# A change to a kernel

A Trainium2 kernel in raw Bass. Each change is traced through the code before it is run; then its result is given, and at the end why.

## The inputs

From the reference program:

~~~python
D_MODEL = 1024
BATCH = 1
SEQ = 1024
DEPTH = 1
DEC_BATCH = 8
DEC_SEQ = 16
PAST_LEN = 512
CHUNK = 64
Q_BLOCK = 128
EPS = 1e-6
M_HEAD_DIM = 64
M_INNER = D_MODEL
M_HEADS = M_INNER // M_HEAD_DIM
M_GROUPS = 4
M_HPG = M_HEADS // M_GROUPS
M_STATE = 128
CONV_W = 4
CONV_DIM = M_INNER + 2 * M_GROUPS * M_STATE
SB_HEAD_DIM = 64
SB_HEADS = D_MODEL // SB_HEAD_DIM
SB_WIDTH = SB_HEADS * SB_HEAD_DIM
SB_SCALE = SB_HEAD_DIM ** -0.5
D_FF = -(-8 * D_MODEL // (3 * 256)) * 256
PLE_DIM = 256
OFF_Z = 0
OFF_XBC = OFF_Z + M_INNER
OFF_DT = OFF_XBC + CONV_DIM
OFF_Q = OFF_DT + M_HEADS
OFF_K = OFF_Q + SB_WIDTH
OFF_V = OFF_K + SB_WIDTH
OFF_GA = OFF_V + SB_WIDTH
OFF_GB = OFF_GA + D_MODEL
IN_COLS = OFF_GB + D_MODEL
kernel_name = "ssd_stickbreaking_gated_hybrid_step"
~~~

The reference program's inputs, by name, type and shape:

~~~text
x_prompt: float32 [1, 1024, 1024]
x_sample: float32 [8, 16, 1024]
cache_k: float32 [1, 8, 16, 512, 64]
cache_v: float32 [1, 8, 16, 512, 64]
state_conv: float32 [1, 8, 3, 2048]
state_ssm: float32 [1, 8, 16, 64, 128]
p_prompt: float32 [1, 1, 1024, 256]
p_sample: float32 [1, 8, 16, 256]
norm_mix_g: float32 [1, 1024]
w_in: float32 [1, 1024, 8208]
conv_w: float32 [1, 4, 2048]
conv_b: float32 [1, 2048]
dt_bias: float32 [1, 16]
a_log: float32 [1, 16]
d_skip: float32 [1, 16]
mnorm_g: float32 [1, 1024]
w_a: float32 [1, 1024, 1024]
w_b: float32 [1, 1024, 1024]
w_out: float32 [1, 1024, 1024]
norm_ffn_g: float32 [1, 1024]
w_gate: float32 [1, 1024, 2816]
w_up: float32 [1, 1024, 2816]
w_down: float32 [1, 2816, 1024]
norm_ple_g: float32 [1, 1024]
w_ple_gate: float32 [1, 1024, 1024]
w_ple: float32 [1, 256, 1024]
final_norm_g: float32 [1024]
~~~

## The kernel

This version passes the check below. Parts that the changes do not touch are left out, as marked.

~~~python
import numpy as np
from collections import namedtuple
from contextlib import ExitStack
import concourse.bass as bass
from concourse import mybir
from concourse.alu_op_type import AluOpType as ALU
F32 = mybir.dt.float32
F32R = mybir.dt.float32r
BF16 = mybir.dt.bfloat16
ACT = mybir.ActivationFunctionType
ds = bass.ds
D, SEQ, NB, TD, PAST = 1024, 1024, 8, 16, 512
EPS = 1e-6
NEG = -1e30
P = 128
KT = D // P
ROWS = SEQ + NB * TD
RT = ROWS // P
RBN = 384
NRB = ROWS // RBN
PT = SEQ // P
HD, NH, NG, HPG, NS = 64, 16, 4, 4, 128
# ... lines 23 to 28 left out
OFF_DT = OFF_XBC + XBC
OFF_Q = OFF_DT + NH
# ... lines 31 to 36 left out
HEAD = 4
START, DMA_HEAD = 1, 16
V_MIX, V_CW, V_CB, V_MN, V_FFN, V_PLE, V_ALL = 0, 8, 72, 88, 96, 104, 112
# ... lines 40 to 57 left out
def turn_columns(u):
    kind, t, h, s0, n, first = UNITS[u][:6]
    end = SEQ
    if not first:
# ... lines 62 to 65 left out
class WeightStream:
    def __init__(self, S):
        self.S = S
    def load(self, sp, u0, per, i, src):
        S = self.S
        sp.wait_ge(S.lo_done, HEAD + u0 - 1 + i * per)
        dst = S.raw[u0 % 2][:, 0:src.shape[1] * src.shape[2]].rearrange("p (k c) -> p k c", k=src.shape[1])
        sp.dma_start(dst, src).then_inc(S.raw_in[u0 % 2], 16)
    def split_hi(self, act, u0, per, i, last_block, cols=D, home=None):
        S = self.S
        hi = S.w_hi[u0 % 2][:, 0:cols] if home is None else home[0]
        act.wait_ge(S.raw_in[u0 % 2], (u0 // 2 + 1) * 16 + i * (per // 2 * 16))
        if last_block is not None:
            act.wait_ge(S.acc_done, last_block)
        act.activation(hi, S.raw[u0 % 2][:, 0:cols], ACT.Copy).then_inc(S.hi_done, 1)
    def split_lo(self, dve, u0, per, i, last_block, cols=D, home=None):
        S = self.S
        hi, lo = (S.w_hi[u0 % 2][:, 0:cols], S.w_lo[u0 % 2][:, 0:cols]) if home is None else home
        dve.wait_ge(S.hi_done, HEAD + u0 + 1 + i * per)
        if last_block is not None:
            dve.wait_ge(S.acc_done, last_block)
        dve.tensor_tensor(lo, S.raw[u0 % 2][:, 0:cols], hi.bitcast(F32), ALU.subtract).then_inc(S.lo_done, 1)
def product_block(S, pe, slot, acc, rhs, rb, ready, free, kts=KT, more=None, before=None):
    if ready is not None:
        pe.wait_ge(S.lo_done, ready)
    pe.wait_ge(*free)
    hi = S.w_hi[slot][:, 0:kts * P].rearrange("p (k c) -> p k c", k=kts)
    lo = S.w_lo[slot][:, 0:kts * P].rearrange("p (k c) -> p k c", k=kts)
# ... lines 94 to 96 left out
    for k in range(kts):
        if before is not None:
            before(k)
        for w, a in ((hi, a_hi), (hi, a_lo), (lo, a_hi)):
            last = pe.matmul(acc[:, 0:RBN], w[:, k, :], a[:, k, rows],
                             start=(n == 0), stop=(n == 3 * kts - 1 and more is None))
            n += 1
# ... lines 104 to 109 stand in the diff
    dve.tensor_tensor(t, var, out, ALU.mult).then_inc(sem, 1)
    dve.wait_ge(sem, base + 2)
    dve.tensor_tensor(t, t, out, ALU.mult).then_inc(sem, 1)
    dve.wait_ge(sem, base + 3)
# ... lines 114 to 117 left out
def stage_prologue(nc, S, A, first_tiles):
    with ExitStack() as ctx:
        def sb(name, shape, dt=F32):
            return ctx.enter_context(nc.sbuf_tensor(name, shape, dt))
# ... lines 122 to 124 left out
        gain = sb("mix_gain", [P, D])
        vec_rows = sb("vec_rows", [V_ALL, P])
        mean_sq = sb("mean_sq", [P, RT])
# ... lines 128 to 137 stand in the diff
        groups = ((0, 2), (2, 5), (5, RT))
        with nc.Block() as block:
            @block.sync
            def _(sp):
                def rows_in(r):
                    src = A.x_prompt[0, r * P:(r + 1) * P, :] if r < PT else A.x_sample.rearrange("b t d -> (b t) d")
                    sp.dma_start(x_rows[r][:, :], src).then_inc(x_in[r], 16)
# ... lines 145 to 152 stand in the diff
                    n = v.shape[0] // P
                    sp.dma_start(vec_rows[at:at + n, :], v.rearrange("(k p) -> k p", p=P)).then_inc(vec_in, 16)
                sp.dma_start(vec_rows[V_CW:V_CB, :],
# ... lines 156 to 165 stand in the diff
                def link(ins):
                    count[0] += 1
                    ins.then_inc(made, 1)
# ... lines 169 to 174 left out
                fill(S.ident[:, :], 0.0)
                sel(S.ident[:, :], S.ident[:, :], ALU.not_equal, 1.0, 0, [[-1, P]], 1)
# ... lines 177 to 186 left out
                link(pool.tensor_copy(S.ident_b[:, :], S.ident[:, :]))
# ... lines 188 to 199 left out
            def _(act):
                act.nop().then_inc(S.hi_done, HEAD)
                act.nop().then_inc(S.acc_read_a, HEAD)
# ... lines 203 to 215 left out
                def high(r):
                    act.wait_ge(x_t, r + 1)
                    act.activation(S.R0_hi[:, :, r * P:(r + 1) * P], pt[r % 3][:, :, :], ACT.Copy).then_inc(hi_ev, 1)
# ... lines 219 to 224 left out
                for r, later in enumerate(((5,), (6, 7), (8,))):
                    high(r)
                    for m in later:
                        square(m)
# ... lines 229 to 235 stand in the diff
                for s in (S.lo_done, S.acc_read_v, S.tp_drained, S.p_done, S.dve_steps.sem):
                    dve.nop().then_inc(s, HEAD)
                dve.wait_ge(gain_in, 16)
# ... lines 239 to 246 left out
                def low(r):
                    dve.wait_ge(hi_ev, r + 1)
                    cols = slice(r * P, (r + 1) * P)
                    dve.tensor_tensor(S.R0_lo[:, :, cols], pt[r % 3][:, :, :],
                                      S.R0_hi[:, :, cols].bitcast(F32), ALU.subtract).then_inc(lo_ev, 1)
                for g, (r0, r1) in enumerate(groups):
                    factors(g)
                    for r in range(r0, r1):
                        dve.scalar_tensor_tensor(x_rows[r][:, :], x_rows[r][:, :], rstd[:, r:r + 1],
# ... lines 256 to 276 stand in the diff
                        pe.wait_ge(lo_ev, r - 2)
# ... lines 278 to 285 stand in the diff
    for t in range(PT):
        n = (t + 1) * P
        top = max(0, n - n % 512 if n % 512 else n - 512)
        out.append(("p", t, top, n - top, True, top == 0))
# ... lines 290 to 294 left out
DU = double_units()
ND = len(DU)
def units_of(d):
# ... lines 298 to 300 left out
    _, t, s0, n, first, final = DU[d]
    return [("p", t, h, s0, n, first, final) for h in range(2)]
UNITS = [u for d in range(ND) for u in units_of(d)]
# ... lines 304 to 310 left out
TURN_AT = {d + LAG + 1: j for j, d in enumerate(S_AT)}
# ... lines 312 to 332 left out
def block_slot(last, m):
    return next(n for n, at in enumerate(FILL[last]) if any(x[0] == m and x[2] == KT for x in at))
# ... lines 335 to 354 left out
        if last and s in DT_AT:
# ... lines 356 to 364 left out
TP_PAIRS = len(KV) + NTP * (NH // 2 - 1) + len(TP[True])
STAGE_OF = (1, 0, 1, 0, 1, 0, None, None, None, 0, 1, 0)
class Turn:
    def __init__(self, i, par, last=False):
        self.i, self.par, self.last = i, par, last
    def tp(self, ev):
        return HEAD + len(KV) + NTP * self.i + TP[self.last].index(ev) + 1
    def bank_free(self, ev):
# ... lines 373 to 379 stand in the diff
        def sb(name, shape, dt=F32):
            return ctx.enter_context(nc.sbuf_tensor(name, shape, dt))
        sem = S.sem
        q_hi, q_lo = sb("q_hi", [P, ROWS], F32R), sb("q_lo", [P, ROWS], F32R)
# ... lines 384 to 396 left out
        kc_t = sb("k_cache_t", [P, 4, PAST])
        o_t = sb("o_t", [P, ROWS])
        o_s = sb("o_sample", [P, P])
# ... lines 400 to 406 stand in the diff
        kc_in, vc_in, o_stored = [sem(f"kc_in{n}") for n in range(4)], sem("vc_in"), sem("o_st")
        kv_stored = [sem(f"kv_st{n}") for n in range(2)]
        gate_stored = [sem(f"gt_st{n}") for n in range(3)]
        raw, mag, rate = [kv_out[0][:, :, :].rearrange("p r c -> p (r c)")[:, a:b]
                          for a, b in ((0, RT * NH), (RT * NH, 2 * RT * NH), (2 * RT * NH, 2 * RT * NH + NH))]
        by_head = [v.rearrange("p (r h) -> p r h", h=NH) for v in (raw, mag)]
# ... lines 413 to 435 left out
        def sync(sp):
# ... lines 437 to 462 left out
            def store_gate(t, rb):
                sp.wait_ge(S.acc_read_a, b_end(t.i, (3 if t.last else 6) + rb))
                sp.dma_start(S.d_gate_a[ds(t.i, 1), :, rb * RBN:(rb + 1) * RBN].rearrange("a p n -> (a p) n"),
                             gate[rb % 2][:, :]).then_inc(gate_stored[rb], 16)
            def weight(t, j):
                if t.last:
                    src = next_tiles[4 + j]
                elif isinstance(t.i, int):
                    src = next_tiles[j]
# ... lines 472 to 477 stand in the diff
                for m in range(3):
                    if j < 2:
                        store_rows(0, 3 * j + m, pre_tp(KV[3 * j + m]))
                S.W.load(sp, u0 + 4 + j, 4, 0, tiles(p, n))
# ... lines 482 to 504 left out
        def tensor(pe):
            def product(block, tile, m, k0, k1):
                a, slot, rb = acc[block % 2], (u0 + tile) % 2, m % 3
                hi, lo = [w[slot][:, :].rearrange("p (k c) -> p k c", k=KT) for w in (S.w_hi, S.w_lo)]
                rows = slice(rb * RBN, (rb + 1) * RBN)
                for k in range(k0, k1):
                    for n, (w, x) in enumerate(((hi, S.R0_hi), (hi, S.R0_lo), (lo, S.R0_hi))):
                        last = pe.matmul(a[:, 0:RBN], w[:, k, :], x[:, k, rows],
                                         start=(k == 0 and n == 0), stop=(k == KT - 1 and n == 2))
                if k1 == KT:
                    last.then_inc(S.acc_done, 1)
            def fill(t, slot):
                for m, k0, k1 in FILL[t.last][slot]:
                    if k0 == 0:
                        pe.wait_ge(S.lo_done, HEAD + u0 + PRE_TILES + 4 * t.i + m // 3 + 1)
                        pe.wait_ge(S.acc_read_a, b_end(t.i, m) - 2)
                    product(b0 + PRE_BLOCKS + m, PRE_TILES + m // 3, m, k0, k1)
            def turn_rows(ev, n, staged, free):
                pe.wait_ge(S.acc_read_a, staged)
# ... lines 524 to 527 left out
                for r in range(3):
                    last = pe.transpose(out[:, r * P:(r + 1) * P], src[:, r * P:(r + 1) * P], S.ident[:, :])
                last.then_inc(S.tp_done, 1)
            def rows_of(t, slot):
                for ev in ROWS_AT[t.last][slot]:
# ... lines 533 to 536 left out
            def cache_t(t, b):
                pe.wait_ge(kc_in[b % 4], 128 * t.i + 64 * (b // 4 + 1))
                out = open_tp(t, ("cache", b))
                for s in range(4):
                    last = pe.transpose(out[:, s * P:(s + 1) * P], kc[:, b % 4, s, :, :].rearrange("p h d -> p (h d)"), S.ident[:, :])
                last.then_inc(S.tp_done, 1)
            def scores(t, d):
                pe.wait_ge(S.gg_done, HEAD + NU * t.i + 2 * d)
                if DU[d][0] == "p":
                    _, r, s0, n, first, final = DU[d]
                    if first and r % 3 == 0:
                        pe.wait_ge(packed, 6 * t.i + 3 + r // 3 + 1)
                    cut = s0 + n > r * P
                    for m, (q, k) in enumerate(((q_hi, k_hi), (q_lo, k_hi), (q_hi, k_lo))):
# ... lines 551 to 573 left out
            def transposes(t, d):
                for u in (2 * d, 2 * d + 1):
# ... lines 576 to 579 left out
                    for c in range(n // P):
                        src = w[:, c:PAST:4] if kind == "old" else w[:, c * P:(c + 1) * P]
                        last = pe.transpose(out[:, c * P:(c + 1) * P], src, S.ident[:, :])
                    last.then_inc(S.tp_done, 1)
            def values(t, d):
# ... lines 585 to 588 left out
                if DU[d][0] == "p":
                    _, r, s0, n, first, final = DU[d]
                    if first:
                        pe.wait_ge(S.o_read, HEAD + NO * t.i + o_bank(d))
                    for c in range(n // P):
                        for h, w in enumerate((w0, w1)):
                            last = pe.matmul(o[64 * h:64 * h + 64, 0:P],
                                             v_rows[t.par][:, s0 // P + c, 64 * h:64 * h + 64], w[:, c, :],
                                             start=(first and c == 0), stop=(final and c == n // P - 1))
# ... lines 598 to 608 left out
            def turn_o(t, j):
                pe.wait_ge(S.o_read, HEAD + NO * t.i + O_BANKS.index(("s", j)) + 1)
                out = open_tp(t, ("o", j))
                pe.transpose(out[:, 0:P], o_s[:, :], S.ident[:, :]).then_inc(S.tp_done, 1)
            def dt_rows(t):
                pe.wait_ge(S.acc_read_a, b_end(t.i, 2))
                out = open_tp(t, ("dt", 0))
                for r in range(RT):
                    last = pe.transpose(out[:, 32 * r:32 * r + 32], S.dt_t[0:32, r * P:(r + 1) * P], S.ident[0:32, 0:32])
                last.then_inc(S.tp_done, 1)
            def dt_totals(t):
                pe.wait_ge(dt_dve, 4)
                out = open_tp(t, ("dt", 1))
                n, n0 = PT * NH, RT * NH
# ... lines 623 to 628 left out
                                     S.same_batch[:, 0:P:TD], start=True, stop=True)
                last.then_inc(S.tp_done, 1)
            def pre_rows(m):
# ... lines 632 to 640 stand in the diff
                for s in range(STEPS):
                    if s < ND:
                        scores(t, s)
# ... lines 644 to 657 left out
        def scalar(act):
            def evict_qk(src, buf, kind, rb, par):
# ... lines 660 to 669 left out
                act.activation(buf[:, :], src, ACT.Copy).then_inc(S.acc_read_a, 1)
            def pre_block(m):
                act.wait_ge(S.acc_done, pre_end(m))
                src, buf = acc[(b0 + m) % 2][:, 0:RBN], stage[m % 2]
# ... lines 674 to 678 left out
                if m // 3 == 1:
                    act.activation(buf[:, :], src, ACT.Copy).then_inc(S.acc_read_a, 1)
                else:
                    evict_qk(src, buf, "q" if m >= 6 else "k", m % 3, 0)
            def copy_block(t, m):
                act.wait_ge(S.acc_done, b_end(t.i, m))
                src = acc[(b0 + PRE_BLOCKS + m) % 2][:, 0:RBN]
                kind, rb, n = "kvgq"[m // 3], m % 3, 6 * (t.i + 1)
                if kind == "g":
# ... lines 688 to 693 left out
                    act.activation(gate[rb % 2][:, :], src, ACT.Sigmoid).then_inc(S.acc_read_a, 1)
# ... lines 695 to 705 left out
                if kind == "v":
                    act.activation(buf[:, :], src, ACT.Copy).then_inc(S.acc_read_a, 1)
                else:
                    evict_qk(src, buf, kind, rb, 1 - t.par)
            def last_block(t, m):
# ... lines 711 to 713 left out
                act.wait_ge(S.acc_done, b_end(t.i, m))
                rb = m % 3
                act.activation(S.dt_t[:, rb * RBN:(rb + 1) * RBN], acc[(b0 + PRE_BLOCKS + m) % 2][:, 0:RBN], ACT.Copy)\
                   .then_inc(S.acc_read_a, 1)
            def copy_block_gate(t, rb):
                act.wait_ge(S.acc_done, b_end(t.i, 3 + rb))
# ... lines 720 to 725 left out
                act.activation(gate[rb % 2][:, :], acc[(b0 + PRE_BLOCKS + 3 + rb) % 2][:, 0:RBN], ACT.Sigmoid)\
                   .then_inc(S.acc_read_a, 1)
# ... lines 728 to 786 left out
        def vector(dve):
            def low(buf, kind, rb, par, staged):
                cols = slice(rb * RBN, (rb + 1) * RBN)
                dve.wait_ge(S.acc_read_a, staged)
                hi, lo = (q_hi, q_lo) if kind == "q" else (k_hi[par], k_lo[par])
                dve.tensor_tensor(lo[:, cols], buf[:, :], hi[:, cols].bitcast(F32), ALU.subtract).then_inc(packed, 1)
# ... lines 793 to 830 left out
            def over_tiles(v):
                return v.unsqueeze(1).to_broadcast([P, RT, NH])
            def logits(t):
                dve.wait_ge(S.tp_done, t.tp(("dt", 0)))
                for n, per in enumerate((KV0, KV1)):
                    dve.wait_ge(kv_stored[n], DMA_HEAD + N * per)
                src = tp[TP[t.last].index(("dt", 0)) % 3]
                dve.tensor_tensor(by_head[0], src[:, 0:32 * RT].rearrange("p (r c) -> p r c", c=32)[:, :, 0:NH],
# ... lines 839 to 841 left out
            def step_sizes():
# ... lines 843 to 849 left out
                dve.tensor_copy(S.dt_t[:, 0:D].rearrange("p (h d) -> p h d", h=NH),
                                S.dta[:, PT, :].unsqueeze(2).to_broadcast([P, NH, HD])).then_inc(dt_dve, 1)
            def totals(t):
                n = RT * NH
# ... lines 854 to 864 left out
            def scan(t, u):
                n, first = UNITS[u][4:6]
# ... lines 867 to 869 left out
                if first:
# ... lines 871 to 873 left out
                lf = left[left_of(u)]
                k = keep[u % 2]
                dve.tensor_tensor_scan(rev(lf, c0, c1), rev(k, 0, n), rev(k, 0, n),
                                       lf[:, c1:c1 + 1], ALU.mult, ALU.bypass).then_inc(S.p_done, 1)
# ... lines 878 to 883 stand in the diff
                if 1 <= m <= 6:
                    drain_rows(0, 0, KV[m - 1], tp[(m - 1) % 2], pre_tp(KV[m - 1]))
                if m % 3 == 2:
                    S.W.split_lo(dve, u0 + 2 + m // 3, 4, 0, pre_end(m))
            for t in turns(dve.Fori):
                for s in range(STEPS):
# ... lines 890 to 908 left out
                    for m in BLOCKS_AT[t.last][s]:
                        if not t.last and m // 3 in (0, 3):
                            low(stage[STAGE_OF[m]], "kvgq"[m // 3], m % 3, 1 - t.par, b_end(t.i, m))
                        if m % 3 == 2:
                            S.W.split_lo(dve, u0 + PRE_TILES + 2 + m // 3, 4, t.i, b_end(t.i, m))
# ... lines 914 to 934 left out
def stage_ssd(nc, S, A, b0, ba0, u0, t0, tiles, next_tiles):
    BPI, PER = 24, 8
    HC = HPG * HD
    with ExitStack() as ctx:
        def sb(name, shape, dt=F32):
            return ctx.enter_context(nc.sbuf_tensor(name, shape, dt))
        def bank(name):
            return ctx.enter_context(nc.psum_tensor(name, [P, 512], F32))
# ... lines 943 to 969 left out
        acc = [bank("sacc1"), bank("sacc0")][::-1]
# ... lines 971 to 982 left out
        S.y_stored = y_st
# ... lines 984 to 1055 left out
        def tensor(pe):
# ... lines 1057 to 1059 left out
            def product(i, n):
                product_block(S, pe, (u0 + n // 3) % 2, acc[n % 2], rhs, n % 3,
                              HEAD + u0 + PER * i + n // 3 + 1,
                              (S.acc_read_a, HEAD + ba0 + BPI * i + n - 1))
# ... lines 1064 to 1187 left out
        def scalar(act):
# ... lines 1189 to 1191 left out
            def copy_block(i, n):
                act.wait_ge(S.acc_done, b_end(i, n))
# ... lines 1194 to 1214 left out
                ins.then_inc(S.acc_read_a, 1)
# ... lines 1216 to 1223 left out
            def z_sig(i, q):
                act.wait_ge(silu_done, START + 4 * i + 4)
                act.wait_ge(silu_z, START + 2 * i + q)
                act.wait_ge(S.acc_read_a, a_end(i, 14 + 3 * q))
                act.activation(sg[:, :], zt[:, q, :], ACT.Sigmoid).then_inc(sg_done, 1)
            def gb_sig(i, q):
                act.wait_ge(S.acc_read_a, a_end(i, 20 + 3 * q))
# ... lines 1231 to 1277 left out
        def vector(dve):
# ... lines 1279 to 1299 left out
            def conv(i, m):
                q = SSD_ORDER[m]
                dve.wait_ge(S.acc_read_a, a_end(i, 3 * m + 2))
# ... lines 1303 to 1400 left out
            dve.wait_ge(S.acc_done, b_end(0, 0))
# ... lines 1402 to 1471 left out
def tools(nc, S, ctx, tag):
    def sb(name, shape, dt=F32):
        return ctx.enter_context(nc.sbuf_tensor(f"{tag}_{name}", shape, dt))
    def bank(name):
        return ctx.enter_context(nc.psum_tensor(f"{tag}_{name}", [P, 512], F32))
    def sem(name):
        return S.sem(f"{tag}_{name}")
    return sb, bank, sem
# ... lines 1480 to 1495 left out
def stage_attention_out(nc, S, A, ctx, b0, bv0, u0, tiles, next_tiles):
    sb, bank, sem = tools(nc, S, ctx, "a")
# ... lines 1498 to 1501 left out
    acc = S.bank[0:6]
# ... lines 1503 to 1505 left out
    hi_done, lo_done = sem("hi"), sem("lo")
    S.part_stored, S.y_split = stored, lo_done
    def sync(sp):
        for s in stored:
            sp.nop().then_inc(s, DMA_HEAD)
        def source(src, m, j):
            sp.wait_ge(lo_done, m - 1)
# ... lines 1513 to 1515 left out
        for m in range(KT):
            if m >= 4:
                sp.wait_ge(lo_done, m - 3)
# ... lines 1519 to 1532 left out
    def tensor(pe):
        for j in range(2):
            pe.wait_ge(S.lo_done, HEAD + u0 + j + 1)
        parts = [[w[(u0 + j) % 2][:, :].rearrange("p (k c) -> p k c", k=KT) for w in (S.w_hi, S.w_lo)]
                 for j in range(2)]
        for k in range(KT):
            pe.wait_ge(lo_done, k + 1)
            for n in range(6):
                hi, lo = parts[n // 3]
# ... lines 1542 to 1544 left out
                if k == KT - 1:
                    last.then_inc(S.acc_done, 1)
# ... lines 1547 to 1550 left out
    def scalar(act):
# ... lines 1552 to 1554 left out
        with act.Fori(0, KT // 2) as i:
            for j in range(2):
                act.wait_ge(src_in[j], 16 * (KT // 4 + 1) + 16 * i)
                act.activation(flat_tile(S.R0_hi, 2 * i + j), src_t[j][:, :], ACT.Copy).then_inc(hi_done, 1)
                S.W.split_hi(act, u0 + j + 2, 2, i, HEAD + b0 + 6 * i + 3 * j + 3)
    def vector(dve):
        for m in range(KT):
# ... lines 1562 to 1564 left out
            dve.tensor_tensor(S.R1_lo[:, m, :], first_src[m % 4][:, :], S.R1_hi[:, m, :].bitcast(F32),
                              ALU.subtract).then_inc(lo_done, 1)
        with dve.Fori(0, KT // 2) as i:
            for n in range(6):
# ... lines 1569 to 1572 left out
                dve.wait_ge(S.acc_done, HEAD + b0 + 6 * i + n + 1)
                dve.tensor_tensor(out[j][:, rb_cols(n % 3)], acc[n][:, 0:RBN], gate[j][:, rb_cols(n % 3)],
                                  ALU.mult).then_inc(S.acc_read_v, 1)
                if n % 3 == 1:
                    dve.wait_ge(hi_done, 2 * i + KT + j + 1)
                    dve.tensor_tensor(flat_tile(S.R0_lo, 2 * i + j), src_t[j][:, :],
                                      flat_tile(S.R0_hi, 2 * i + j).bitcast(F32), ALU.subtract)\
                       .then_inc(lo_done, 1)
# ... lines 1581 to 1583 left out
def stage_merge(nc, S, A, ctx, b0, bv0, u0, tiles, next_tiles):
    sb, bank, sem = tools(nc, S, ctx, "b")
# ... lines 1586 to 1588 left out
    acc = S.bank[0:6]
    gate_in = [sem("gate_in0"), sem("gate_in1")]
    hi_done, sum_done, lo_done = sem("hi"), sem("sum"), sem("lo")
    S.merged = lo_done
    def sync(sp):
# ... lines 1594 to 1596 left out
        def work(i, j, last):
            if not last:
                sp.wait_ge(lo_done, 6 * i + 3 * j + 3)
# ... lines 1600 to 1621 left out
    def vector(dve):
        def low(i, n):
# ... lines 1624 to 1626 left out
            dve.tensor_tensor(S.R1_lo[:, d, cols].rearrange("p a n -> p (a n)"), part[j][:, cols],
                              S.R1_hi[:, d, cols].rearrange("p a n -> p (a n)").bitcast(F32),
                              ALU.subtract).then_inc(lo_done, 1)
        with dve.Fori(0, KT // 2) as i:
            for n in range(6):
# ... lines 1632 to 1634 left out
                dve.wait_ge(S.acc_done, HEAD + b0 + 6 * i + n + 1)
# ... lines 1636 to 1644 left out
def stage_out(nc, S, A, ctx, b0, bv0, u0, tiles, next_tiles):
    sb, bank, sem = tools(nc, S, ctx, "c")
# ... lines 1647 to 1650 left out
    acc = S.bank[0:6]
    x_in, stored = [sem("x_in0"), sem("x_in1")], [sem("st0"), sem("st1")]
    S.x_stored = stored
# ... lines 1654 to 1656 left out
    S.first_x = first_x
# ... lines 1658 to 1663 left out
    hi_done, lo_done, sq_done, ss_done, col_done, zeroed = (
        sem("hi"), sem("lo"), sem("sq"), sem("ss"), sem("col"), sem("zeroed"))
    S.hf_split, S.x_squares = lo_done, ss_done
# ... lines 1667 to 1678 left out
        def block(i, n, before=None):
# ... lines 1680 to 1712 left out
    def vector(dve):
        dve.nop().then_inc(lo_done, START)
        dve.memset(S.ss[:, :], 0.0).then_inc(zeroed, 1)
        with dve.Fori(0, KT // 2) as i:
            dve.wait_ge(hi_done, START + 6 * i)
            dve.wait_ge(lo_done, START + 6 * i)
            dve.tensor_copy(gcol[:, :], S.vec[:, ds(V_FFN + 2 * i, 2)]).then_inc(col_done, 1)
            dve.wait_ge(col_done, i + 1)
            for n in range(6):
# ... lines 1722 to 1725 left out
                dve.wait_ge(S.acc_done, HEAD + b0 + 6 * i + n + 1)
                dve.tensor_copy(xs[j][:, cols], acc[n][:, 0:RBN]).then_inc(S.acc_read_v, 1)
                dve.wait_ge(hi_done, START + 6 * i + n + 1)
                d = ds(2 * i + j, 1)
                dve.scalar_tensor_tensor(S.R0_lo[:, d, cols].rearrange("p a n -> p (a n)"), xs[j][:, cols],
                                         gcol[:, j:j + 1],
                                         S.R0_hi[:, d, cols].rearrange("p a n -> p (a n)").bitcast(F32),
                                         ALU.mult, ALU.subtract).then_inc(lo_done, 1)
# ... lines 1734 to 1749 left out
def stage_ffn(nc, S, A, ctx, own, b0, bv0, u0, next_tiles):
    N = FT // 2
    sb, bank, sem = tools(nc, S, ctx, "f")
# ... lines 1753 to 1758 left out
    sb, bank, sem = tools(nc, S, own, "f")
    first_emb = [sb(f"first_emb_{n}", [P, 2 * P], F32R)[:, :] for n in ("hi", "lo")]
# ... lines 1761 to 1763 left out
    first_gate_w = [sb(f"first_gate_{n}", [P, D], F32R)[:, :] for n in ("hi", "lo")]
    squares = gs + sg
    acc, sums = S.bank[0:6], S.bank[6:8]
    x_in = sem("x_in")
    p_in, pt_done, phi_done, plo_done = sem("p_in"), sem("pt"), sem("phi"), sem("plo")
    sum_done, var_done, root_done = sem("sum"), sem("var"), sem("root")
    sg_done, hi_done, sq_done, xg_done = sem("sg"), sem("hi"), sem("sq"), sem("xg")
# ... lines 1771 to 1773 left out
    S.f = Store()
    S.f.rstd, S.f.gs, S.f.sg, S.f.p_hi, S.f.p_lo = rstd, gs, sg, p_hi, p_lo
    S.f.first_gate, S.f.first_emb = first_gate_w, first_emb
    S.f.plo_done, S.f.ss_done, S.f.xg_done = plo_done, ss_done, xg_done
# ... lines 1778 to 1783 left out
    def slot(part, n):
# ... lines 1785 to 1788 left out
    def sync(sp):
        for s in S.x_stored:
            sp.wait_ge(s, DMA_HEAD + 16 * KT // 2)
        sp.wait_ge(S.acc_done, HEAD + b0)
# ... lines 1793 to 1804 left out
    def tensor(pe, first_gate, first_emb_block):
        def up(i, part, n, before=None):
# ... lines 1807 to 1812 left out
        def down(i):
            for n in range(24):
# ... lines 1815 to 1818 left out
                pe.wait_ge(S.lo_done, HEAD + u0 + 4 + 6 * (i - 1) + (0 if final else 2) + half + 1)
# ... lines 1820 to 1832 left out
                last.then_inc(S.acc_done, 1)
# ... lines 1834 to 1883 left out
    def scalar(act):
# ... lines 1885 to 1890 left out
        def highs(i, k):
            for rb in range(3):
                act.wait_ge(hid_done, 6 * i + 3 * k + rb + 1)
                if k == 0 and rb == 0 and not (isinstance(i, int) and i == 0):
                    act.wait_ge(S.acc_done, HEAD + b0 + blk(i, "down", 24))
                act.activation(act_hi[:, k, rb_cols(rb)], hid[k][:, rb_cols(rb)], ACT.Copy).then_inc(hi_done, 1)
        split(u0 + 2, 2, 0, HEAD + b0 + 3)
        for rb in range(NRB):
# ... lines 1899 to 1925 left out
        for d in range(KT):
            for rb in range(3):
# ... lines 1928 to 1931 left out
                act.activation(S.R0_hi[:, d, rb_cols(rb)], x[:, d, rb_cols(rb)], ACT.Copy,
                               scale=S.vec[:, V_PLE + d:V_PLE + d + 1]).then_inc(hi_done, 1)
# ... lines 1934 to 1942 left out
    def vector(dve):
        def gate_up(i, part, k):
            for rb in range(3):
                n = blk(i, part, rb)
                dve.wait_ge(S.acc_done, HEAD + b0 + n + 1)
# ... lines 1948 to 1951 left out
            for rb in range(3):
# ... lines 1953 to 1955 left out
                dve.wait_ge(S.acc_done, HEAD + b0 + n + 1)
# ... lines 1957 to 1976 left out
        def down(i, final=False):
            b = HEAD + b0 + 12 + 36 * (i - 1) + (0 if final else 6)
            for n in range(24):
                d, rb = n // 3, n % 3
                dve.wait_ge(S.acc_done, b + n + 1)
# ... lines 1982 to 2009 left out
        for rb in range(NRB):
# ... lines 2011 to 2013 left out
        for rb in range(NRB):
# ... lines 2015 to 2056 left out
def stage_end(nc, S, A, ctx, b0, bv0, u0):
    sb, bank, sem = tools(nc, S, ctx, "p")
# ... lines 2059 to 2062 left out
    last_gate = [sb(f"last_gate_{n}", [P, D], F32R)[:, :] for n in ("hi", "lo")]
    last_emb = [sb(f"last_emb_{n}", [P, 2 * P], F32R)[:, :] for n in ("hi", "lo")]
# ... lines 2065 to 2081 left out
    def product(pe, a, hi, lo, rhs, rb, kts, k0=0, k1=None):
        k1 = kts if k1 is None else k1
        wh, wl = [w[:, 0:kts * P].rearrange("p (k c) -> p k c", k=kts) for w in (hi, lo)]
        for k in range(k0, k1):
            for m, (w, r) in enumerate(((wh, rhs[0]), (wh, rhs[1]), (wl, rhs[0]))):
                last = pe.matmul(a[:, 0:RBN], w[:, k, :], r[:, k, rb_cols(rb)],
                                 start=(k == 0 and m == 0), stop=(k == kts - 1 and m == 2))
        if k1 == kts:
            last.then_inc(S.acc_done, 1)
    def first_gate(pe, k, banks, free):
        for rb in range(NRB):
            if k == 0:
                pe.wait_ge(S.lo_done, HEAD + u0 + 1)
# ... lines 2095 to 2097 left out
    def first_emb_block(pe, rb):
        if rb == 0:
            pe.wait_ge(plo_done, 6)
            pe.wait_ge(S.lo_done, HEAD + u0 + 2)
        pe.wait_ge(S.acc_read_v, HEAD + bv0 - 2 + rb)
        product(pe, embs[rb], *f.first_emb, (p_hi, p_lo), rb, 2)
    def sync(sp):
        sp.wait_ge(S.acc_done, HEAD + b0)
# ... lines 2106 to 2115 left out
    def tensor(pe):
        for rb in range(NRB):
# ... lines 2118 to 2122 left out
        def emb_block(i, rb, free):
            pe.wait_ge(S.lo_done, HEAD + u0 + 2 * i + 2)
# ... lines 2125 to 2127 left out
        with pe.Fori(1, ND2) as i:
            for rb in range(NRB):
                pe.wait_ge(S.lo_done, HEAD + u0 + 2 * i + 1)
# ... lines 2131 to 2134 left out
        def turn(r, k0=0, k1=KT):
# ... lines 2136 to 2147 left out
        for rb in range(NRB):
            for e in range(4):
                hi, lo, u = last_weights(e)
                pe.wait_ge(S.lo_done, HEAD + u + 1)
# ... lines 2152 to 2163 left out
        for rb in range(NRB):
# ... lines 2165 to 2188 left out
        for rb in range(NRB):
# ... lines 2190 to 2202 left out
    def vector(dve):
        dve.nop().then_inc(mul_done, START)
        for rb in range(NRB):
# ... lines 2206 to 2208 left out
        def scaled(m, a, g, rb, done=None):
            dve.wait_ge(S.acc_done, HEAD + b0 + (m + 1 if done is None else done))
            dve.tensor_tensor(g[:, :], a[:, 0:RBN], rstd[:, rb_cols(rb)], ALU.mult).then_inc(S.acc_read_v, 1)
        def added(m, a, g, e, sig, xv):
            dve.wait_ge(S.acc_done, HEAD + b0 + m + 1)
# ... lines 2214 to 2221 left out
        for rb in range(NRB):
# ... lines 2223 to 2255 left out
        for rb in range(NRB):
            m, rows = 6 * ND2 + 4 * rb, range(3 * rb - 3, 3 * rb) if rb else ()
            dve.wait_ge(mul_done, START + 3 * ND2 + 2 * rb)
            scaled(m, S.bank[0], gs[0], rb)
            added(m + 1, S.bank[1], gs[0], emb[0], 3 * ND2 + 2 * rb + 1, x[:, ND2, rb_cols(rb)])
# ... lines 2261 to 2264 left out
            scaled(m + 2, S.bank[0], gs[1], rb)
            for r in rows[1:2]:
                row_out(r)
            added(m + 3, S.bank[1], gs[1], emb[1], 3 * ND2 + 2 * rb + 2, x[:, ND2 + 1, rb_cols(rb)])
# ... lines 2269 to 2280 left out
def hybrid_step(nc, A):
    S = Store()
    with ExitStack() as ctx:
        def sb(name, shape, dt=F32):
            return ctx.enter_context(nc.sbuf_tensor(name, shape, dt))
        def sem(name):
            return ctx.enter_context(nc.semaphore(name))
        S.sem = sem
        S.W = WeightStream(S)
        def dram(name):
            return nc.dram_tensor(name, (KT, P, ROWS), F32).ap()
        S.d_gate_a, S.d_gate_b, S.d_o, S.d_y, S.d_part, S.d_x = [
            dram(n) for n in ("s_gate_a", "s_gate_b", "s_o", "s_y", "s_attention_part", "s_x")]
        S.acc_done, S.acc_read_a, S.acc_read_v = sem("acc_done"), sem("acc_read_a"), sem("acc_read_v")
        S.hi_done, S.lo_done, S.raw_in = sem("w_hi_done"), sem("w_lo_done"), [sem("raw_in0"), sem("raw_in1")]
        S.z_done, S.tp_done, S.av_done = sem("z_done"), sem("tp_done"), sem("av_done")
        S.kk_done, S.gg_done, S.o_read = sem("keep_done"), sem("grab_done"), sem("o_read")
        S.tp_drained, S.p_done, S.pw_done = sem("tp_drained"), sem("left_done"), sem("weights_done")
        S.dve_steps = Steps(sem("dve_steps"))
        S.raw = [sb(f"w_raw{n}", [P, D]) for n in range(2)]
        S.w_hi = [sb(f"w_hi{n}", [P, D], F32R) for n in range(2)]
        S.w_lo = [sb(f"w_lo{n}", [P, D], F32R) for n in range(2)]
        S.R0_hi, S.R0_lo = sb("operand0_hi", [P, KT, ROWS], F32R), sb("operand0_lo", [P, KT, ROWS], F32R)
        S.ident, S.ones = sb("ident", [P, P]), sb("ones", [P, P])
        S.ident_b, S.mask_p = sb("ident_bf16", [P, P], BF16), sb("mask_prompt", [P, P], BF16)
        S.mask_s = [sb(f"mask_sample{n}", [P, P], BF16) for n in range(2)]
        S.tri, S.tri_s, S.same_batch = sb("tri", [P, P]), sb("tri_sample", [P, P]), sb("same_batch", [P, P])
        S.vec = sb("vectors", [P, V_ALL])
        S.dt_bias, S.a_log, S.d_heads, S.d_chan = sb("dt_bias", [P, NH]), sb("a_log", [P, NH]), sb("d_heads", [P, NH]), sb("d_chan", [P, KT])
        S.heads = sb("head_values", [P, 5, RT, NH])
        S.dt, S.dta, S.dsum, S.dt_end, S.chunk_decay = [S.heads[:, n, :, :] for n in range(5)]
        S.batch_decay = sb("batch_decay", [P, KT, NB])
        w_in, w_a, w_b, w_out = A.w_in[0], A.w_a[0], A.w_b[0], A.w_out[0]
        def pair_tiles(i, j):
            return wsrc(w_in, (OFF_K, OFF_V, OFF_GA, OFF_Q)[j] + i * P)
# ... lines 2316 to 2320 left out
            return lambda i, j: wsrc(w, (2 * i + j) * P)
        a_t, b_t, c_t = by_two(w_a), by_two(w_b), by_two(w_out)
        first = [pair_tiles(0, 0), pair_tiles(0, 1), pair_tiles(0, 3), pair_tiles(1, 0)]
        ssd_first = [ssd_tiles(0, j) for j in range(4)]
# ... lines 2325 to 2330 stand in the diff
        dt_tile = wsrc(w_in, OFF_DT)
        u = b = ba = bv = 0
# ... lines 2333 to 2340 stand in the diff
        S.stream = edges.enter_context(nc.sbuf_tensor("stream", [P, 4, XP_COLS], F32))
        ssd = stage_ssd(nc, S, A, b, ba, u, t0, ssd_tiles, four(b_t))
        with nc.Block() as block:
            @block.sync
            def _(sp):
                pairs_part.sync(sp)
                ssd.sync(sp)
            @block.tensor
            def _(pe):
                pairs_part.tensor(pe)
                ssd.tensor(pe)
            @block.scalar
            def _(act):
                pairs_part.scalar(act)
                ssd.scalar(act)
            @block.vector
            def _(dve):
                pairs_part.vector(dve)
                ssd.vector(dve)
            @block.gpsimd
            def _(pool):
                pairs_part.gpsimd(pool)
                ssd.gpsimd(pool)
        u, b = u + 8 * NG, b + 8 * NRB * NG
        with ExitStack() as banks, ExitStack() as late:
            with ExitStack() as end:
                S.pair = [end.enter_context(nc.psum_tensor(f"banks{n}", [P, 1024], F32)) for n in range(4)]
            S.bank = [banks.enter_context(nc.psum_tensor(f"bank{n}", [P, 512], F32)) for n in range(8)]
            tiles, blocks = KT, KT * NRB
            with ExitStack() as two:
                S.R1_hi = two.enter_context(nc.sbuf_tensor("operand1_hi", [P, KT, ROWS], F32R))
                S.R1_lo = two.enter_context(nc.sbuf_tensor("operand1_lo", [P, KT, ROWS], F32R))
                S.spare = two.enter_context(nc.sbuf_tensor("spare", [P, 2, ROWS], F32))
                attention = stage_attention_out(nc, S, A, two, b, bv, u, b_t, four(a_t))
                merge = stage_merge(nc, S, A, two, b + blocks, bv + blocks, u + tiles, a_t, four(c_t))
                out = stage_out(nc, S, A, two, b + 2 * blocks, bv + 2 * blocks, u + 2 * tiles, c_t, up_first)
            u, b, bv = u + 3 * tiles, b + 3 * blocks, bv + 3 * blocks
            edges.close()
            S.p_hi = late.enter_context(nc.sbuf_tensor("p_hi", [P, 2, ROWS], F32R))
            S.p_lo = late.enter_context(nc.sbuf_tensor("p_lo", [P, 2, ROWS], F32R))
            S.x_t = late.enter_context(nc.sbuf_tensor("x_t", [P, KT, ROWS], F32))
            with ExitStack() as own:
# ... lines 2383 to 2422 left out
_OUTS = [((1, SEQ, D), "y_prompt"), ((NB, TD, D), "y_sample"),
         ((1, 1, NH, SEQ, HD), "new_k_prompt"), ((1, 1, NH, SEQ, HD), "new_v_prompt"),
         ((1, 1, 3, XBC), "new_conv_prompt"), ((1, 1, NH, HD, NS), "new_ssm_prompt"),
# ... lines 2426 to 2433 left out
    arrays, A = {}, Store()
# ... lines 2435 to 2437 left out
        A.__dict__[name] = nc.dram_tensor(f"in_{name}", a.shape, _mybir.dt.from_np(a.dtype), kind="ExternalInput").ap()
    for shape, name in _OUTS:
        A.__dict__[name] = nc.dram_tensor(f"out_{name}", shape, _mybir.dt.float32, kind="ExternalOutput").ap()
# ... lines 2441 to 2443 left out
~~~

## The check

Each version is built for the chip and then run in the instruction-level simulator with its race detector on. The run must end, and the outputs must be finite and agree with the reference within bounds. A version can fail by a data race, a semaphore race, a deadlock, NaN or inf, wrong values, a read of memory that it has not written, or a refusal by the build. The simulator fills memory that was never written with NaN and refuses most reads of bytes that still belong to an earlier tile.

## Change 1, to the kernel above

~~~diff
--- before.py
+++ after.py
@@ -104,6 +104,14 @@
     if more is not None:
         last = more()
     last.then_inc(S.acc_done, 1)
+def first_product(S, pe, acc, slot, rb, k0, k1):
+    hi, lo = [w[slot][:, :].rearrange("p (k c) -> p k c", k=KT) for w in (S.w_hi, S.w_lo)]
+    for k in range(k0, k1):
+        for n, (w, x) in enumerate(((hi, S.R0_hi), (hi, S.R0_lo), (lo, S.R0_hi))):
+            last = pe.matmul(acc[:, 0:RBN], w[:, k, :], x[:, k, rb * RBN:(rb + 1) * RBN],
+                             start=(k == 0 and n == 0), stop=(k == KT - 1 and n == 2))
+    if k1 == KT:
+        last.then_inc(S.acc_done, 1)
 def inverse_root(dve, var, root, t, out, sem, base):
     dve.reciprocal(out, root).then_inc(sem, 1)
     dve.wait_ge(sem, base + 1)
@@ -128,10 +136,11 @@
         var, root, newton, rstd = [sb(f"mix_{n}", [P, RT]) for n in ("var", "root", "newton", "rstd")]
         mask_f = sb("mask_f", [P, 64])
         mask_g = sb("mask_g", [P, 64])
+        acc = S.acc
         pt = [ctx.enter_context(nc.psum_tensor(f"x_t{n}", [P, KT, P], F32)) for n in range(3)]
-        pv = ctx.enter_context(nc.psum_tensor("vec_t", [P, V_ALL], F32))
         vec_in, par_in, gain_in = sem("vec_in"), sem("par_in"), sem("gain_in")
         x_in = [sem(f"x_in{n}") for n in range(RT)]
+        S.par_in = par_in
         made, sq_done, root_done, h_done = sem("made"), sem("sq_done"), sem("root_done"), sem("h_rows_done")
         x_t, vec_t, hi_ev, lo_ev = sem("x_tdone"), sem("vec_tdone"), sem("h_hi_done"), sem("h_lo_done")
         var_done, newton_done = sem("mix_var_done"), sem("newton_done")
@@ -145,8 +154,12 @@
                 for r in range(2):
                     rows_in(r)
                 sp.dma_start(gain[:, :], A.norm_mix_g[0:1, :].to_broadcast([P, D])).then_inc(gain_in, 16)
-                for r in range(2, RT):
+                for r in range(2, 5):
                     rows_in(r)
+                S.W.load(sp, 0, 2, 0, first_tiles[0])
+                for r in range(5, RT):
+                    rows_in(r)
+                S.W.load(sp, 1, 2, 0, first_tiles[1])
                 table = [(A.norm_mix_g[0], V_MIX), (A.conv_b[0], V_CB), (A.mnorm_g[0], V_MN),
                          (A.norm_ffn_g[0], V_FFN), (A.norm_ple_g[0], V_PLE)]
                 for v, at in table:
@@ -156,10 +169,7 @@
                              A.conv_w[0].rearrange("t (c p) -> (t c) p", p=P)).then_inc(vec_in, 16)
                 for v, dst in ((A.dt_bias, S.dt_bias), (A.a_log, S.a_log), (A.d_skip, S.d_heads)):
                     sp.dma_start(dst[:, :], v[0:1, :].to_broadcast([P, NH])).then_inc(par_in, 16)
-                S.W.load(sp, 0, 2, 0, first_tiles[0])
-                S.W.load(sp, 1, 2, 0, first_tiles[1])
                 S.W.load(sp, 2, 2, 0, first_tiles[2])
-                S.W.load(sp, 3, 2, 0, first_tiles[3])
             @block.gpsimd
             def _(pool):
                 count = [0]
@@ -229,7 +239,8 @@
                 roots(2)
                 for r in range(3, RT):
                     high(r)
-                S.W.split_hi(act, 0, 2, 0, HEAD)
+                    if r == 3:
+                        S.W.split_hi(act, 0, 2, 0, HEAD)
                 S.W.split_hi(act, 1, 2, 0, HEAD)
             @block.vector
             def _(dve):
@@ -256,21 +267,21 @@
                                                  gain[:, :], ALU.mult, ALU.mult).then_inc(h_done, 1)
                         if r >= 2:
                             low(r - 2)
+                        if r == 5:
+                            S.W.split_lo(dve, 0, 2, 0, HEAD)
                 low(RT - 2)
                 low(RT - 1)
-                S.W.split_lo(dve, 0, 2, 0, HEAD)
-                S.W.split_lo(dve, 1, 2, 0, HEAD)
                 dve.wait_ge(vec_t, 1)
-                dve.tensor_copy(S.vec[:, :], pv[:, :])
-                dve.wait_ge(par_in, 48)
-                for h in range(2):
-                    dve.tensor_copy(S.d_chan[64 * h:64 * h + 64, :],
-                                    S.d_heads[64 * h:64 * h + 64, :].rearrange("p (k h) -> p k h", h=2)[:, :, h])
+                dve.tensor_copy(S.vec[:, :], pt[0][:, 0, 0:V_ALL])
             @block.tensor
             def _(pe):
                 for s in (S.acc_done, S.z_done, S.tp_done, S.av_done):
                     pe.nop().then_inc(s, HEAD)
                 pe.wait_ge(made, 2)
+                def first_block(m, k0, k1):
+                    pe.wait_ge(lo_ev, 3 * m + 3)
+                    pe.wait_ge(S.lo_done, HEAD + 1)
+                    first_product(S, pe, acc[m], 0, m, k0, k1)
                 for r in range(RT):
                     pe.wait_ge(h_done, r + 1)
                     if r >= 3:
@@ -278,8 +289,13 @@
                     for k in range(KT):
                         last = pe.transpose(pt[r % 3][:, k, :], x_rows[r][:, k * P:(k + 1) * P], S.ident[:, :])
                     last.then_inc(x_t, 1)
+                    if r >= 6:
+                        first_block(0, 3 * (r - 6), min(3 * (r - 5), KT))
+                first_block(1, 0, 4)
                 pe.wait_ge(vec_in, 6 * 16)
-                pe.transpose(pv[:, :], vec_rows[:, :], S.ident[0:V_ALL, 0:V_ALL]).then_inc(vec_t, 1)
+                pe.wait_ge(lo_ev, RT - 2)
+                pe.transpose(pt[0][:, 0, 0:V_ALL], vec_rows[:, :], S.ident[0:V_ALL, 0:V_ALL]).then_inc(vec_t, 1)
+                first_block(1, 4, KT)
 Engines = namedtuple("Engines", "sync tensor scalar vector gpsimd")
 def double_units():
     out = []
@@ -373,7 +389,7 @@
         return self.tp(ev) - (3 if TP[self.last].index(ev) >= 2 else 2)
     def unit(self, u):
         return HEAD + NU * self.i + u + 1
-def stage_pairs(nc, S, A, b0, u0, tiles, next_tiles):
+def stage_pairs(nc, S, A, b0, u0, tiles, next_tiles, fourth_tile):
     N = NH // 2
     assert NTP % 3 == 2 and NO % 2 == 0 and NU % 4 == 0 and N % 2 == 0, (NTP, NO, NU)
     with ExitStack() as ctx:
@@ -400,7 +416,7 @@
         gate = [sb(f"gate{n}", [P, RBN]) for n in range(2)]
         def bank(name):
             return ctx.enter_context(nc.psum_tensor(name, [P, 512], F32))
-        acc = [bank("acc0"), bank("acc1")]
+        acc = S.acc
         zb = [bank("z0"), bank("z1")]
         tp = [bank("tp0"), bank("tp1"), bank("tp2")]
         ob = bank("o")
@@ -472,6 +488,7 @@
                 else:
                     src = tiles(t.i + (1 if j == 2 else 2), j)
                 S.W.load(sp, u0 + PRE_TILES + 4 + j, 4, t.i, src)
+            S.W.load(sp, u0 + 3, 2, 0, fourth_tile)
             for b in range(4):
                 cache_k(0, b)
             for j, (p, n) in enumerate(((1, 1), (0, 2), (1, 3))):
@@ -632,9 +649,10 @@
                 ev = KV[m]
                 turn_rows(ev, None, pre_end(m), HEAD + m - 1)
             for m in range(PRE_BLOCKS):
-                pe.wait_ge(S.lo_done, HEAD + u0 + m // 3 + 1)
-                pe.wait_ge(S.acc_read_a, HEAD + b0 + m - 1)
-                product(b0 + m, m // 3, m, 0, KT)
+                if m >= 2:
+                    pe.wait_ge(S.lo_done, HEAD + u0 + m // 3 + 1)
+                    pe.wait_ge(S.acc_read_a, HEAD + b0 + m - 1)
+                    product(b0 + m, m // 3, m, 0, KT)
                 if 1 <= m <= 6:
                     pre_rows(m - 1)
             for t in turns(pe.Fori):
@@ -878,6 +896,11 @@
             dve.memset(q_diag[:, :, :, :], 0.0).then_inc(zeroed, 1)
             for n in range(2):
                 dve.memset(left[n][:, SEQ:SEQ + 1], 1.0)
+            S.W.split_lo(dve, u0 + 1, 2, 0, HEAD)
+            dve.wait_ge(S.par_in, 48)
+            for h in range(2):
+                dve.tensor_copy(S.d_chan[64 * h:64 * h + 64, :],
+                                S.d_heads[64 * h:64 * h + 64, :].rearrange("p (k h) -> p k h", h=2)[:, :, h])
             for m in range(PRE_BLOCKS):
                 if m // 3 != 1:
                     low(stage[m % 2], "q" if m >= 6 else "k", m % 3, 0, pre_end(m))
@@ -2325,6 +2348,8 @@
         up_first = [wsrc(w, f * P) for f in range(2) for w in (A.w_gate[0], A.w_up[0])]
         def four(t):
             return [t(0, 0), t(0, 1), t(1, 0), t(1, 1)]
+        early = ExitStack()
+        S.acc = [early.enter_context(nc.psum_tensor(f"acc{n}", [P, 512], F32)) for n in range(2)]
         with ExitStack() as tmp:
             S.tmp = tmp.enter_context(nc.sbuf_tensor("mask_tmp", [P, P], F32))
             stage_prologue(nc, S, A, first)
@@ -2333,8 +2358,9 @@
         with ExitStack() as pairs:
             S.v_rows = [pairs.enter_context(nc.sbuf_tensor(f"v_rows{n}", [P, RT, P], F32)) for n in range(2)]
             S.dt_t = S.v_rows[0][:, :, :].rearrange("p r c -> p (r c)")
-            pairs_part = stage_pairs(nc, S, A, b, u, pair_tiles, [dt_tile, pair_tiles(NH // 2 - 1, 2)] + ssd_first)
+            pairs_part = stage_pairs(nc, S, A, b, u, pair_tiles, [dt_tile, pair_tiles(NH // 2 - 1, 2)] + ssd_first, first[3])
             u, b, ba, t0 = 4 * NH // 2 + 1, (4 * NH // 2 + 1) * NRB, (4 * NH // 2 + 1) * NRB, TP_PAIRS
+        early.close()
         S.o_in = [sem(f"o_in{n}") for n in range(4)]
         S.ss = ctx.enter_context(nc.sbuf_tensor("sq_sums", [P, ROWS], F32))
         edges = ExitStack()
~~~

### Trace

1. Hunks in order.
- New `first_product`: matmuls of `w_hi/w_lo[slot]` with `R0_hi/R0_lo` into `acc`; `acc_done` +1 when `k1 == KT`.
- Prologue: `acc = S.acc`, PSUM `pv` removed, `S.par_in` exported.
- SP: load 0 moves between the row loads and load 1 right behind them; load 3 leaves the prologue.
- ACT: `split_hi(0)` moves behind `high(3)`.
- DVE: `split_lo(0)` moves behind `low(3)` at r = 5; `split_lo(1)` and the `d_chan` copies leave; `S.vec` is read from `pt[0][:, 0, 0:112]`.
- PE: blocks 0 and 1 run in the prologue; the vec transpose goes to `pt[0]` after `lo_ev >= 7`.
- `stage_pairs`: `acc = S.acc`; load 3 first on SP; PE skips products m = 0, 1; DVE gains `split_lo(1)` and the `d_chan` copies.
- `hybrid_step`: `S.acc` allocated in `early`, closed after `pairs`.

2. PSUM space. Each `pt` is 8 × 128 × 4 = 4096 bytes, two banks. Prologue: 2 (acc) + 6 = 8 banks, 16384 bytes, exactly the 8 banks per partition given by the Trainium skill, "PSUM — Partial Sum Buffer". Pairs: acc 2, zb 2, tp 3, ob 1 = 8. Release order: `early` opens before `tmp` and `pairs`, closes after both, so it is last-in first-out for PSUM. It fits. The pairs banks do not shift: acc now sits in banks 0, 1, where it sat before in `stage_pairs` as the first allocation; the rest follow in the same order, so aliasing with the SSD banks is kept.

3. Prologue SP. Load waits are `lo_done >= HEAD + u0 - 1`. Load 0: 3; load 1: 4; both met by the DVE nop of +4. Load 2: 5, met by `split_lo(0)`. Load 2 writes `raw[0]`, read by `split_hi(0)` and `split_lo(0)`; `split_lo(0)` waits `hi_done >= 5`, so both reads are closed. Load 2 is last on SP, so the vec and par DMAs are not held behind it.

4. Load 3, now in pairs: waits `lo_done >= 6`, which is `split_lo(1)` in the pairs DVE stream. Does that split wait on anything behind load 3? It waits `hi_done >= 6` (prologue `split_hi(1)`) and `acc_done >= 4`. Both are met before the block, so no cycle. `raw_in[1]` reaches 32 after loads 1 and 3, as before.

5. Cycle test in the prologue, r = 3 to 8.
- ACT: `high(3)` needs `x_t >= 4`; then `split_hi(0)` needs `raw_in[0] >= 16` and `acc_done >= 4`; `hi_done` becomes 5. Its own two waits depend on SP and the PE nop only.
- DVE r = 5: scale (`h_done` 6), `low(3)` needs `hi_ev >= 4`, `split_lo(0)` needs `hi_done >= 5`. `factors(2)` precedes it and needs ACT's `roots(2)`, which precedes `high(3)`. Then r = 6: `h_done` 7, `low(4)`.
- PE r = 6: `h_done >= 7`, `lo_ev >= 4`, transposes, `first_block(0, 0, 3)` with `lo_ev >= 3`, `lo_done >= 5`. r = 7: k 3..6. r = 8: k 6..min(9, 8) = 8, `acc_done` becomes 5.
- `first_block(1, 0, 4)`: `lo_ev >= 6`; `low(5)` runs at DVE r = 7. `lo_ev >= 7` needs `low(6)` at DVE r = 8, needing `high(6)`, needing `x_t >= 7`. All are reachable; no wait points forward into its own producer.

6. Operand readiness. Block 0 reads columns 0..384 of `R0_hi/R0_lo`, row tiles 0–2; `lo_ev >= 3` covers `low(2)`, which followed `high(2)`. Block 1 reads 384..768, tiles 3–5, under `lo_ev >= 6`. Concurrent writes by `high(6..8)` and `low(6..8)` touch columns 768 and above. `w_hi[0]`, `w_lo[0]` are covered by `lo_done >= 5`. The `S.W.split_hi(act, 1, ...)` write goes to slot 1.

7. Accumulation groups interleaved with transposes. Block 0 opens with `start` at k = 0, n = 0 in bank 0 and stops at k = 7, n = 2; the transposes between write `pt` banks 2–7. The same skill page states that `first_mm` clears only the bank holding the output, so acc0 and acc1 keep their bits. The slices [0,3), [3,6), [6,8) and [0,4), [4,8) each cover k once.

8. Vec transpose into `pt[0][:, 0, 0:112]`. Last readers of `pt[0]` are `high(6)` and `low(6)`; `lo_ev >= 7` closes both. Input is [112, 128], output [128, 112] fp32 in one bank, identity [112, 112]. DVE reads it after `vec_t >= 1`. Bank conflict at that time? PE then writes acc1 (bank 1); ACT `high(7)`, `high(8)` read `pt[1]`, `pt[2]`, and are done anyway since DVE passed `low(8)`. While the transpose writes `pt[0]`, DVE and ACT are on other banks. `tensor_copy` reads only written columns.

9. The acc banks previously aliased `pt[0]`; now nothing else in the prologue touches banks 0–1, and no engine reads acc until the pairs block.

10. Pairs PE. `acc_done` enters at 6. `pre_block(0)` waits `pre_end(0)`, defined in lines left out; counts per block are unchanged in order (block 0 gives 5, block 1 gives 6), so absolute targets hold. Bank mapping: `acc[(b0 + m) % 2]` with b0 = 0 matches `acc[m]`. m = 1: `pre_rows(0)` waits `acc_read_a >= pre_end(0)` itself. m = 2: `lo_done >= 5`, `acc_read_a >= 5`, so acc0 was read. Block 2 needs tiles 6–8, written in the previous Block, as before the change. m = 3: `lo_done >= 6` now comes from the in-block `split_lo(1)`. Removed waits for m = 0, 1 guarded only the removed products.

11. `lo_done` order on DVE: split 1 (6) precedes split 2 at m = 2 (7). Split 2 overwrites `w_lo[0]` after `acc_done >= pre_end(2)`, closing block 2's reads. The new `split_lo(1)` follows memsets of `left` and `q_diag`, disjoint bytes; its inputs `raw[1]` and `w_hi[1]` both start at partition 0.

12. `d_chan` copies: `par_in >= 48` covers three DMAs of 16; `par_in` comes from the `sem` defined in `hybrid_step`, on that function's own stack, so it outlives the prologue's stack. Readers of `d_chan` are left out; they now lie in the same Block as the write. In program order many semaphore-carrying DVE instructions follow the copies before SSD starts. The `dt_bias` read on DVE comes after the same wait.

13. Prologue end: load 2's DMA is in flight without a wait in the block; its consumer `split_hi(2)` waits `raw_in[0] >= 32`, which closes it.

14. Weighing. No certain fault follows from printed lines. The open point is the unsignalled `d_chan` copies against unseen readers, a possible race. The riskiest new access is the transpose into `pt[0]`, closed by `pe.wait_ge(lo_ev, RT - 2)`. The forecast is a pass.

Verdict before the run: it passes the check (chance of passing: 70 in 100).

### Result

The version passed the check. It also gave the right result on a Trainium2 chip.

## Why change 1 passed

A near version read memory that it had not written, or went out of bounds:

~~~text
RuntimeError: Attempt to read data for psum tensor acc0 (id: 6) accessed memory that's potentially conflicting with
  - first_acc0 (line 139, 
~~~

From that version to this one:

~~~diff
--- before.py
+++ after.py
@@ -137,5 +137,5 @@
         mask_f = sb("mask_f", [P, 64])
         mask_g = sb("mask_g", [P, 64])
-        acc = [ctx.enter_context(nc.psum_tensor(f"first_acc{n}", [P, 512], F32)) for n in range(2)]
+        acc = S.acc
         pt = [ctx.enter_context(nc.psum_tensor(f"x_t{n}", [P, KT, P], F32)) for n in range(3)]
         vec_in, par_in, gain_in = sem("vec_in"), sem("par_in"), sem("gain_in")
@@ -417,5 +417,5 @@
         def bank(name):
             return ctx.enter_context(nc.psum_tensor(name, [P, 512], F32))
-        acc = [bank("acc0"), bank("acc1")]
+        acc = S.acc
         zb = [bank("z0"), bank("z1")]
         tp = [bank("tp0"), bank("tp1"), bank("tp2")]
@@ -2349,4 +2349,6 @@
         def four(t):
             return [t(0, 0), t(0, 1), t(1, 0), t(1, 1)]
+        early = ExitStack()
+        S.acc = [early.enter_context(nc.psum_tensor(f"acc{n}", [P, 512], F32)) for n in range(2)]
         with ExitStack() as tmp:
             S.tmp = tmp.enter_context(nc.sbuf_tensor("mask_tmp", [P, P], F32))
@@ -2359,4 +2361,5 @@
             pairs_part = stage_pairs(nc, S, A, b, u, pair_tiles, [dt_tile, pair_tiles(NH // 2 - 1, 2)] + ssd_first, first[3])
             u, b, ba, t0 = 4 * NH // 2 + 1, (4 * NH // 2 + 1) * NRB, (4 * NH // 2 + 1) * NRB, TP_PAIRS
+        early.close()
         S.o_in = [sem(f"o_in{n}") for n in range(4)]
         S.ss = ctx.enter_context(nc.sbuf_tensor("sq_sums", [P, ROWS], F32))
~~~

The change writes blocks 0 and 1 in the prologue, through `first_product(S, pe, acc[m], 0, m, k0, k1)`, and reads them one stage later, in `pre_block`: `acc[(b0 + m) % 2][:, 0:RBN]`, while the pairs stage skips those products under `if m >= 2`. This crossing could most easily have broken. The deciding rule comes from the check and the message: the simulator refuses most reads of bytes that still belong to an earlier tile.

The near version wrote the blocks into prologue-scoped `first_acc{n}`, then declared `bank("acc0")` over the same memory. Its first access to `acc0` was a read of bytes written under `first_acc0`, which is the pair of tensors in the message; the reader is likely the ScalarE eviction of block 0 (`evict_qk`), as the message names no instruction.

The passing version closes this with `acc = S.acc` in both stages. `S.acc` is allocated in `early` before `stage_prologue` and released by `early.close()` only after `stage_pairs` is built, so writer and reader use one tensor. With `b0` = 0 the index matches `acc[m]`, and PSUM stays at 2 + 6 = 8 banks in the prologue.

No chip run of the near version is shown. The Trainium skill, "PSUM — Partial Sum Buffer", states that nothing resets PSUM data within a process, so the same banks would likely have held the right sums.

The trace in hindsight. Steps 2 and 10 decided it: `early` outlives both stages, 8 banks in each, and `acc[(b0 + m) % 2]` matches `acc[m]`. The trace never asked under which tensor name blocks 0 and 1 are written and read, the fault of the near version; step 14 named the `pt[0]` transpose as riskiest instead.

Step 5 rested on left-out `factors` and `roots`, step 10 on left-out `pre_end`, step 12 on the unseen readers of `d_chan` and `dt_bias`, step 13 on the unprinted call of `split_hi(2)`. The bank numbers in steps 2, 7, 8 and 9 assume allocation in declaration order.

The pass settles the doubt of step 14 for the check: no race was reported on `d_chan`.

To carry over. When matmuls move into an earlier stage while their eviction stays in the later one, check that both stages use the same PSUM tensor object and that its allocation spans both. A newly declared tensor over the same bank is refused by the simulator when it is read before it has itself been written.
